# Quad transposes moved from TensorE and PSUM to DMA transposes of 16-bit planes, with a delayed join

A Trainium2 kernel in Tile, reviewed for correctness before it was run.

## The reference

~~~python
import jax, jax.numpy as jnp
from jax import lax
import numpy as np
D_MODEL = 2048
BATCH = 1
SEQ = 256
DEPTH = 1
N_HEADS_A = D_MODEL // 256
HEAD_DIM_A = 128
WIDTH_A = N_HEADS_A * HEAD_DIM_A
MOBA_BLOCK = 256
MOBA_TOPK = 3
Q_CHUNK = 128
SGU_WIDTH = D_MODEL // 2
SGU_GROUPS = 8
SGU_GROUP_DIM = SGU_WIDTH // SGU_GROUPS
SGU_CHUNK = 128
N_MEM = 256
N_HEADS_M = 4
HEAD_DIM_M = D_MODEL // 8
WIDTH_M = N_HEADS_M * HEAD_DIM_M
D_FF = -(-8 * D_MODEL // (3 * 256)) * 256
N_BRANCH = 3
W_IN_COLS = 3 * WIDTH_A + 2 * SGU_WIDTH + WIDTH_M + N_BRANCH * D_MODEL
SPLITS = [WIDTH_A, 2 * WIDTH_A, 3 * WIDTH_A, 3 * WIDTH_A + SGU_WIDTH,
          3 * WIDTH_A + 2 * SGU_WIDTH, 3 * WIDTH_A + 2 * SGU_WIDTH + WIDTH_M]
NEG_INF = -1e30
EPS = 1e-6
kernel_name = 'hybrid_moba_gmlp_memxattn_block'
def rmsnorm(x, g):
    xf = x.astype(jnp.float32)
    y = xf * lax.rsqrt(jnp.mean(xf * xf, axis=-1, keepdims=True) + EPS)
    return (y * g.astype(jnp.float32)).astype(x.dtype)
def alibi_slopes(n_heads):
    return 2.0 ** (-8.0 * jnp.arange(1, n_heads + 1, dtype=jnp.float32) / n_heads)
def moba_attention(q, k, v):
    B, H, S, dh = q.shape
    nb = -(-S // MOBA_BLOCK)
    pad = nb * MOBA_BLOCK - S
    kb = jnp.pad(k, ((0, 0), (0, 0), (0, pad), (0, 0))).reshape(B, H, nb, MOBA_BLOCK, dh)
    vb = jnp.pad(v, ((0, 0), (0, 0), (0, pad), (0, 0))).reshape(B, H, nb, MOBA_BLOCK, dh)
    slopes = alibi_slopes(H)
    q = q * dh ** -0.5
    kmean = jnp.mean(kb.astype(jnp.float32), axis=3)
    gate = jnp.einsum('bhtd,bhnd->bhtn', q.astype(jnp.float32), kmean)
    q_block = jnp.arange(S) // MOBA_BLOCK
    past = jnp.arange(nb)[None, :] < q_block[:, None]
    gate = jnp.where(past, gate, NEG_INF)
    n_sel = min(MOBA_TOPK, nb)
    _, sel = lax.top_k(gate, n_sel)
    nq = S // Q_CHUNK
    qc = jnp.moveaxis(q.reshape(B, H, nq, Q_CHUNK, dh), 2, 0)
    selc = jnp.moveaxis(sel.reshape(B, H, nq, Q_CHUNK, n_sel), 2, 0)
    bi = jnp.arange(B)[:, None, None, None]
    hi = jnp.arange(H)[None, :, None, None]
    def one_chunk(args):
        qi, si, c = args
        t = c * Q_CHUNK + jnp.arange(Q_CHUNK)
        own = (c * Q_CHUNK) // MOBA_BLOCK
        k_sel = kb[bi, hi, si]
        v_sel = vb[bi, hi, si]
        s_pos = si[..., None] * MOBA_BLOCK + jnp.arange(MOBA_BLOCK)
        sc_sel = jnp.einsum('bhqd,bhqnkd->bhqnk', qi, k_sel).astype(jnp.float32)
        dist_sel = (t[None, None, :, None, None] - s_pos).astype(jnp.float32)
        sc_sel = sc_sel - slopes[None, :, None, None, None] * dist_sel
        valid = jnp.arange(n_sel) < own
        sc_sel = jnp.where(valid[:, None], sc_sel, NEG_INF)
        k_own = lax.dynamic_index_in_dim(kb, own, axis=2, keepdims=False)
        v_own = lax.dynamic_index_in_dim(vb, own, axis=2, keepdims=False)
        o_pos = own * MOBA_BLOCK + jnp.arange(MOBA_BLOCK)
        dist_own = (t[:, None] - o_pos[None, :]).astype(jnp.float32)
        sc_own = jnp.einsum('bhqd,bhkd->bhqk', qi, k_own).astype(jnp.float32)
        sc_own = jnp.where(dist_own >= 0, sc_own - slopes[None, :, None, None] * dist_own, NEG_INF)
        sc = jnp.concatenate([sc_sel.reshape(B, H, Q_CHUNK, n_sel * MOBA_BLOCK), sc_own], axis=-1)
        p = jax.nn.softmax(sc, axis=-1).astype(v.dtype)
        p_sel = p[..., :n_sel * MOBA_BLOCK].reshape(B, H, Q_CHUNK, n_sel, MOBA_BLOCK)
        p_own = p[..., n_sel * MOBA_BLOCK:]
        return (jnp.einsum('bhqnk,bhqnkd->bhqd', p_sel, v_sel)
                + jnp.einsum('bhqk,bhkd->bhqd', p_own, v_own))
    out = lax.map(one_chunk, (qc, selc, jnp.arange(nq)))
    return jnp.moveaxis(out, 0, 2).reshape(B, H, S, dh)
def spatial_gating(u, v, g, w_s, b_s):
    B, S, _ = u.shape
    u = jax.nn.gelu(u)
    v = rmsnorm(jax.nn.gelu(v), g)
    nc = S // SGU_CHUNK
    vc = v.reshape(B, nc, SGU_CHUNK, SGU_GROUPS, SGU_GROUP_DIM)
    w = w_s * jnp.tril(jnp.ones((SGU_CHUNK, SGU_CHUNK), dtype=w_s.dtype))
    mixed = jnp.einsum('gts,bnsgc->bntgc', w, vc) + b_s.T[None, None, :, :, None]
    return u * mixed.reshape(B, S, SGU_WIDTH)
def memory_attention(qm, km, vm):
    sc = jnp.einsum('bshd,bmhd->bhsm', qm, km).astype(jnp.float32) * HEAD_DIM_M ** -0.5
    p = jax.nn.softmax(sc, axis=-1).astype(vm.dtype)
    return jnp.einsum('bhsm,bmhd->bshd', p, vm)
def setup_inputs(seed: int = 0) -> dict:
    key = jax.random.key(seed)
    ks = jax.random.split(key, 20)
    f32 = jnp.float32
    def nrm(k, shape, fan_in):
        return jax.random.normal(k, shape, f32) * fan_in ** -0.5
    def gain(k, shape):
        return 1.0 + 0.01 * jax.random.normal(k, shape, f32)
    return {
        'x': jax.random.normal(ks[0], (BATCH, SEQ, D_MODEL), f32),
        'mem': jax.random.normal(ks[1], (BATCH, N_MEM, D_MODEL), f32),
        'g_mix': gain(ks[2], (DEPTH, D_MODEL)),
        'w_in': nrm(ks[3], (DEPTH, D_MODEL, W_IN_COLS), D_MODEL),
        'gq_a': gain(ks[4], (DEPTH, HEAD_DIM_A)),
        'gk_a': gain(ks[5], (DEPTH, HEAD_DIM_A)),
        'g_sgu': gain(ks[6], (DEPTH, SGU_WIDTH)),
        'w_sgu': nrm(ks[7], (DEPTH, SGU_GROUPS, SGU_CHUNK, SGU_CHUNK), SGU_CHUNK),
        'b_sgu': gain(ks[8], (DEPTH, SGU_GROUPS, SGU_CHUNK)),
        'gq_m': gain(ks[9], (DEPTH, HEAD_DIM_M)),
        'gk_m': gain(ks[10], (DEPTH, HEAD_DIM_M)),
        'g_mem': gain(ks[11], (DEPTH, D_MODEL)),
        'w_mem_kv': nrm(ks[12], (DEPTH, D_MODEL, 2 * WIDTH_M), D_MODEL),
        'w_branch': nrm(ks[13], (DEPTH, N_BRANCH, WIDTH_A, D_MODEL), WIDTH_A),
        'w_out': nrm(ks[14], (DEPTH, D_MODEL, D_MODEL), D_MODEL),
        'g_ffn': gain(ks[15], (DEPTH, D_MODEL)),
        'w_gate_up': nrm(ks[16], (DEPTH, D_MODEL, 2 * D_FF), D_MODEL),
        'w_down': nrm(ks[17], (DEPTH, D_FF, D_MODEL), D_FF),
    }
def reference(x, mem, g_mix, w_in, gq_a, gk_a, g_sgu, w_sgu, b_sgu, gq_m, gk_m, g_mem,
              w_mem_kv, w_branch, w_out, g_ffn, w_gate_up, w_down):
    B, S, _ = x.shape
    M = mem.shape[1]
    for l in range(DEPTH):
        h = rmsnorm(x, g_mix[l])
        z = h @ w_in[l]
        qa, ka, va, ub, vb, qm, gates = jnp.split(z, SPLITS, axis=-1)
        qa = rmsnorm(qa.reshape(B, S, N_HEADS_A, HEAD_DIM_A), gq_a[l]).transpose(0, 2, 1, 3)
        ka = rmsnorm(ka.reshape(B, S, N_HEADS_A, HEAD_DIM_A), gk_a[l]).transpose(0, 2, 1, 3)
        va = va.reshape(B, S, N_HEADS_A, HEAD_DIM_A).transpose(0, 2, 1, 3)
        ya = moba_attention(qa, ka, va).transpose(0, 2, 1, 3).reshape(B, S, WIDTH_A)
        yb = spatial_gating(ub, vb, g_sgu[l], w_sgu[l], b_sgu[l])
        kvm = rmsnorm(mem, g_mem[l]) @ w_mem_kv[l]
        km, vm = jnp.split(kvm, 2, axis=-1)
        km = rmsnorm(km.reshape(B, M, N_HEADS_M, HEAD_DIM_M), gk_m[l])
        vm = vm.reshape(B, M, N_HEADS_M, HEAD_DIM_M)
        qm = rmsnorm(qm.reshape(B, S, N_HEADS_M, HEAD_DIM_M), gq_m[l])
        ym = memory_attention(qm, km, vm).reshape(B, S, WIDTH_M)
        ga, gb, gm = jnp.split(jax.nn.sigmoid(gates), N_BRANCH, axis=-1)
        merged = (ga * (ya @ w_branch[l, 0]) + gb * (yb @ w_branch[l, 1])
                  + gm * (ym @ w_branch[l, 2]))
        x = x + merged @ w_out[l]
        hf = rmsnorm(x, g_ffn[l])
        gt, up = jnp.split(hf @ w_gate_up[l], 2, axis=-1)
        x = x + (jax.nn.silu(gt) * up) @ w_down[l]
    return x
_first_inputs = setup_inputs
def setup_inputs(seed=0):
    import zlib
    import numpy as np
    out = dict(_first_inputs(seed))
    spreads = {}
    factors = {'g_mix': 8.0,
     'gq_a': 8.0,
     'gk_a': 8.0,
     'g_sgu': 8.0,
     'b_sgu': 8.0,
     'gq_m': 8.0,
     'gk_m': 8.0,
     'g_mem': 8.0,
     'g_ffn': 8.0}
    for name, (base, spread) in spreads.items():
        noise = np.random.default_rng([zlib.crc32(name.encode()), seed]).standard_normal(out[name].shape)
        drawn = base * np.exp(spread * noise) if base else spread * noise
        out[name] = __import__('jax').numpy.asarray(drawn.astype(out[name].dtype))
    for name, factor in factors.items():
        out[name] = (out[name] * factor).astype(out[name].dtype)
    return out
_narrow_inputs = setup_inputs
def setup_inputs(seed=0):
    out = dict(_narrow_inputs(seed))
    wider = {'gq_a': 5.14,
     'gk_a': 4.36,
     'g_sgu': 8.7,
     'b_sgu': 6.76,
     'gq_m': 4.72,
     'gk_m': 4.47,
     'g_mem': 4.82,
     'g_ffn': 5.66}
    for name, times in wider.items():
        mean = out[name].mean()
        out[name] = (mean + times * (out[name] - mean)).astype(out[name].dtype)
    return out
_drawn_inputs = setup_inputs
def setup_inputs(seed=0):
    import zlib
    import numpy as np
    out = dict(_drawn_inputs(seed))
    spreads = {}
    factors = {}
    for name, (base, spread) in spreads.items():
        noise = np.random.default_rng([zlib.crc32(name.encode()), seed]).standard_normal(out[name].shape)
        drawn = base * np.exp(spread * noise) if base else spread * noise
        out[name] = __import__('jax').numpy.asarray(drawn.astype(out[name].dtype))
    for name, factor in factors.items():
        out[name] = (out[name] * factor).astype(out[name].dtype)
    return out
~~~

## The kernel before

This version passed the check below.

~~~python
import math
from collections import deque
from contextlib import ExitStack
import concourse.bass as bass
import concourse.tile as tile
from concourse import mybir
from concourse._compat import with_exitstack
F32 = mybir.dt.float32
F32R = mybir.dt.float32r
AF = mybir.ActivationFunctionType
ALU = mybir.AluOpType
AX = mybir.AxisListType
P = 128
S = 256
NT = S // P
D = 2048
KD = D // P
NC = 512
HA = 8
HM = 4
WA = 1024
DFF = 5632
NFF = DFF // NC
EPS = 1e-6
COL_Q, COL_K, COL_V, COL_U, COL_VB, COL_QM, COL_G = 0, 1024, 2048, 3072, 4096, 5120, 6144
NK = 2
GAIN_NAMES = ["g_mem", "g_mix", "g_ffn", "gq_a", "gk_a", "gq_m", "gk_m", "b_sgu"]
GAINS = {"mem": 0, "mix": 16, "ffn": 32, "qa": 48, "ka": 49, "qm": 50, "km": 52, "b": 54}
NGAIN = 62
@with_exitstack
def hybrid_block(ctx: ExitStack, tc: tile.TileContext, x, xT, memr, memT_in, gains, g_sgu, w_sguT, w_in, w_mem_kv,
                 w_branch, w_out, w_gate_up, w_down, out):
    nc = tc.nc
    cp = ctx.enter_context(tc.tile_pool(name="cp", bufs=1))
    big = ctx.enter_context(tc.tile_pool(name="big", bufs=14))
    wk = ctx.enter_context(tc.tile_pool(name="wk", bufs=12))
    wr = ctx.enter_context(tc.tile_pool(name="wr", bufs=6))
    wsp = ctx.enter_context(tc.tile_pool(name="wsp", bufs=4))
    st = ctx.enter_context(tc.tile_pool(name="st", bufs=8))
    ps_acc = ctx.enter_context(tc.tile_pool(name="ps_acc", bufs=4, space=bass.MemoryType.PSUM))
    ps_tp = ctx.enter_context(tc.tile_pool(name="ps_tp", bufs=2, space=bass.MemoryType.PSUM))
    ps_sm = ctx.enter_context(tc.tile_pool(name="ps_sm", bufs=2, space=bass.MemoryType.PSUM))
    def bigt(shape, dtype=F32, nm="big"):
        return big.tile(shape, dtype, tag="big", name=nm)
    def quad(nm):
        return bigt([P, 2, 4, S], F32R, nm)
    def wkt(nm="wk"):
        return wk.tile([P, NC], F32, tag="wk", name=nm)
    def stt(n, nm="st"):
        return st.tile([P, 16], F32, tag="st", name=nm)[:, :n]
    def acct():
        return ps_acc.tile([P, NC], F32, tag="acc", name="acc")
    def tpt():
        return ps_tp.tile([P, NC], F32, tag="tp", name="tp")
    def smt():
        return ps_sm.tile([P, NC], F32, tag="sm", name="sm")
    def rawt():
        return wr.tile([P, NK * NC], F32, tag="raw", name="raw")
    gT = cp.tile([P, NGAIN], F32, name="gT")
    nc.scalar.dma_start(gT, gains)
    ident = cp.tile([P, P], F32, name="ident")
    nc.gpsimd.memset(ident, 0.0)
    nc.gpsimd.affine_select(out=ident, in_=ident, compare_op=ALU.not_equal, fill=1.0, base=0,
                            pattern=[[-1, P]], channel_multiplier=1)
    mhalf = cp.tile([P, 16], F32, name="mhalf")
    nc.vector.memset(mhalf, -0.5)
    warm = cp.tile([P, 16], F32, name="warm")
    nc.scalar.activation(warm, mhalf, AF.Copy)
    for nm, n, s in (("qa", 1, 128.0 ** -0.5), ("qm", 2, 256.0 ** -0.5), ("b", 8, 0.5)):
        o = GAINS[nm]
        nc.vector.tensor_scalar_mul(gT[:, o:o + n], gT[:, o:o + n], s)
    dist = cp.tile([P, 3 * P], F32, name="dist")
    nc.gpsimd.iota(dist[:, 0:P], pattern=[[-1, P]], base=0, channel_multiplier=1,
                   allow_small_or_imprecise_dtypes=True)
    nc.gpsimd.iota(dist[:, P:3 * P], pattern=[[-1, 2 * P]], base=P, channel_multiplier=1,
                   allow_small_or_imprecise_dtypes=True)
    nc.gpsimd.affine_select(out=dist[:, 0:P], in_=dist[:, 0:P], compare_op=ALU.is_ge, fill=1e33, base=0,
                            pattern=[[-1, P]], channel_multiplier=1)
    nc.gpsimd.affine_select(out=dist[:, P:3 * P], in_=dist[:, P:3 * P], compare_op=ALU.is_ge, fill=1e33, base=P,
                            pattern=[[-1, 2 * P]], channel_multiplier=1)
    def gcol(nm, i=0):
        return gT[:, GAINS[nm] + i:GAINS[nm] + i + 1]
    def rpow(dst, src):
        nc.gpsimd.tensor_tensor(out=dst, in0=src, in1=mhalf[:, :src.shape[1]], op=ALU.pow)
    later, clock = deque(), [0]
    def defer(f, units=1):
        later.append((clock[0] + units, f))
    def tick():
        clock[0] += 1
        if later and later[0][0] < clock[0]:
            later.popleft()[1]()
    def flush():
        while later:
            later.popleft()[1]()
    def split_evac(hi, lo, src, scale):
        if isinstance(scale, float):
            nc.scalar.activation(hi, src, AF.Copy, scale=scale)
        else:
            nc.scalar.activation(hi, src, AF.Identity, scale=scale)
        nc.vector.scalar_tensor_tensor(lo, src, scale, hi.bitcast(F32), op0=ALU.mult, op1=ALU.subtract)
    def split_w(raw, hi, lo):
        nc.scalar.activation(hi, raw, AF.Copy)
        nc.vector.tensor_tensor(out=lo, in0=raw, in1=hi.bitcast(F32), op=ALU.subtract)
    def unit_tiles():
        raw = rawt()
        hi = wsp.tile([P, NK, NC], F32R, tag="whi", name="whi")
        lo = wsp.tile([P, NK, NC], F32R, tag="wlo", name="wlo")
        return raw.rearrange("p (k n) -> p k n", k=NK), hi, lo
    def load_w(src):
        raw, hi, lo = unit_tiles()
        nc.sync.dma_start(raw, src.rearrange("p (k n) -> p k n", k=NK))
        split_w(raw, hi, lo)
        return hi, lo
    def product(src, quads, first=None, last=False):
        accs = [acct() for _ in range(NT)]
        nk = 4 * len(quads)
        def mms(k, t, hi, lo):
            q, i = quads[k // 4], k % NK
            a_hi = q[:, 0, k % 4, t * P:(t + 1) * P]
            a_lo = q[:, 1, k % 4, t * P:(t + 1) * P]
            nc.tensor.matmul(accs[t], a_hi, hi[:, i, :], start=(k == 0), stop=False)
            nc.tensor.matmul(accs[t], a_hi, lo[:, i, :], start=False, stop=False)
            nc.tensor.matmul(accs[t], a_lo, hi[:, i, :], start=False, stop=(k == nk - 1))
        if last:
            units = [load_w(src[u]) for u in range(nk // NK)]
            for t in range(NT):
                for k in range(nk):
                    mms(k, t, *units[k // NK])
            return accs
        for u in range(nk // NK):
            hi, lo = first(u, src[u]) if first else load_w(src[u])
            tick()
            for k in range(u * NK, (u + 1) * NK):
                for t in range(NT):
                    mms(k, t, hi, lo)
        return accs
    def quad_half(q, half, tiles, c0, scale):
        ps = tpt().rearrange("p (c s) -> p c s", c=2)
        for c in range(2):
            cc = c0 + (2 * half + c) * P
            for t in range(NT):
                nc.tensor.transpose(ps[:, c, t * P:(t + 1) * P], tiles[t][:, cc:cc + P], ident)
        if scale is None:
            split_evac(q[:, 0, 2 * half:2 * half + 2, :], q[:, 1, 2 * half:2 * half + 2, :], ps, 1.0)
        else:
            for c in range(2):
                ch = 2 * half + c
                split_evac(q[:, 0, ch, :], q[:, 1, ch, :], ps[:, c, :], scale(c0 // P + ch))
    def to_quad(nm, tiles, c0=0, scale=None):
        q = quad(nm)
        for half in range(2):
            defer(lambda half=half: quad_half(q, half, tiles, c0, scale))
        return q
    def quad_in(src, i, q, g):
        raw = rawt().rearrange("p (c s) -> p c s", c=4)
        nc.sync.dma_start(raw, src[:, 4 * i:4 * (i + 1), :])
        for c in range(4):
            split_evac(q[:, 0, c, :], q[:, 1, c, :], raw[:, c, :], gcol(g, 4 * i + c))
    def row_rstd(stats, r):
        mv = stt(2, "mv")
        nc.vector.bn_aggr(mv, stats)
        ms = stt(1, "ms")
        nc.vector.scalar_tensor_tensor(ms, mv[:, 0:1], mv[:, 0:1], mv[:, 1:2], op0=ALU.mult, op1=ALU.add)
        nc.vector.tensor_scalar_add(ms, ms, EPS)
        rpow(r, ms)
    def rows_rstd(src, nm):
        rs = [cp.tile([P, 1], F32, name=f"rstd_{nm}{t}") for t in range(NT)]
        def go(t):
            stats = st.tile([P, D // NC, 6], F32, tag="bn", name="bn", bufs=4)
            for h in range(2):
                raw = rawt()
                nc.sync.dma_start(raw, src[t * P:(t + 1) * P, h * 2 * NC:(h + 1) * 2 * NC])
                for c in range(2):
                    nc.vector.bn_stats(stats[:, 2 * h + c, :], raw[:, c * NC:(c + 1) * NC])
            row_rstd(stats, rs[t])
        for t in range(NT):
            defer(lambda t=t: go(t))
        return rs
    def head_norm(acc, rstd, hd):
        nh = NC // hd
        y = wkt("y")
        nc.scalar.activation(y, acc, AF.Identity, scale=rstd)
        sq = wkt("sq")
        nc.scalar.activation(sq, acc, AF.Square, scale=rstd)
        ss = stt(nh, "ss")
        nc.vector.tensor_reduce(out=ss, in_=sq.rearrange("p (h d) -> p h d", h=nh), axis=AX.X, op=ALU.add)
        nc.vector.tensor_scalar(ss, ss, 1.0 / hd, EPS, op0=ALU.mult, op1=ALU.add)
        r = stt(nh, "r")
        rpow(r, ss)
        y3 = y.rearrange("p (h d) -> p h d", h=nh)
        nc.vector.tensor_tensor(out=y3, in0=y3, in1=r[:, :, None].to_broadcast([P, nh, hd]), op=ALU.mult)
        return y
    def heads_T(dst, y, c0, t, hd, g):
        ps = tpt().rearrange("p (c s) -> p c s", c=4)
        for c in range(4):
            nc.tensor.transpose(ps[:, c, :], y[:, c * P:(c + 1) * P], ident)
        nj = hd // P
        for j in range(nj):
            nc.scalar.activation(dst[:, c0 + j:c0 + 4:nj, t * P:(t + 1) * P], ps[:, j:4:nj, :], AF.Identity,
                                 scale=gcol(g, j))
    def heads(dst, accs, rs, n, hd, g):
        for t in range(NT):
            y = head_norm(accs[t], rs[t], hd)
            defer(lambda y=y, t=t: heads_T(dst, y, 4 * n, t, hd, g), 2)
    memT = [quad("memT") for _ in range(4)]
    def first(u, src):
        if u:
            if u % 2 == 0:
                quad_in(memT_in, u // 2, memT[u // 2], "mem")
            return load_w(src)
        raw, hi, lo = unit_tiles()
        q, mraw = memT[0], rawt().rearrange("p (c s) -> p c s", c=4)
        src = src.rearrange("p (k n) -> p k n", k=NK)
        nc.sync.dma_start(mraw[:, 0, :], memT_in[:, 0, :])
        nc.sync.dma_start(raw[:, 0, :], src[:, 0, :])
        nc.sync.dma_start(raw[:, 1, :], src[:, 1, :])
        nc.sync.dma_start(mraw[:, 1:4, :], memT_in[:, 1:4, :])
        for c in range(4):
            split_evac(q[:, 0, c, :], q[:, 1, c, :], mraw[:, c, :], gcol("mem", c))
            if c < NK:
                split_w(raw[:, c, :], hi[:, c, :], lo[:, c, :])
        return hi, lo
    kmT = bigt([P, 2 * HM, S], F32, "kmT")
    vm = bigt([P, NT, WA], F32, "vm")
    hT = [quad("hT") for _ in range(4)]
    accs = product(w_mem_kv[0], memT, first=first)
    rstd_m = rows_rstd(memr, "m")
    defer(lambda: heads(kmT, accs, rstd_m, 0, 256, "km"))
    accs1 = product(w_mem_kv[1], memT)
    heads(kmT, accs1, rstd_m, 1, 256, "km")
    for i in range(4):
        defer(lambda i=i: quad_in(xT, i, hT[i], "mix"))
    rstd = rows_rstd(x, "x")
    for n in range(2):
        vaccs = product(w_mem_kv[2 + n], memT)
        for t in range(NT):
            nc.scalar.activation(vm[:, t, n * NC:(n + 1) * NC], vaccs[t], AF.Identity, scale=rstd_m[t])
    flush()
    qmT = bigt([P, 2 * HM, S], F32, "qmT")
    for n in range(2):
        accs = product(w_in[COL_QM // NC + n], hT)
        heads(qmT, accs, rstd, n, 256, "qm")
    def softmax_rows(sc, parts):
        n = len(parts)
        mx, sm, rs = stt(n, "mx"), stt(n, "sum"), stt(n, "rs")
        for i, (a, b) in enumerate(parts):
            nc.vector.tensor_reduce(out=mx[:, i:i + 1], in_=sc[:, a:b], axis=AX.X, op=ALU.max, negate=True)
        for i, (a, b) in enumerate(parts):
            nc.scalar.activation(sc[:, a:b], sc[:, a:b], AF.Exp, bias=mx[:, i:i + 1], accum_out=sm[:, i:i + 1])
        nc.vector.reciprocal(rs, sm)
        for i, (a, b) in enumerate(parts):
            nc.vector.tensor_scalar_mul(sc[:, a:b], sc[:, a:b], rs[:, i:i + 1])
    def pipelined(n, stages):
        for step in range(n + len(stages) - 1):
            for i, f in enumerate(stages):
                if 0 <= step - i < n:
                    defer(lambda f=f, j=step - i: f(j))
    yM = [quad("yM") for _ in range(2)]
    sc_m, pT_m = {}, {}
    def mem_scores(h):
        ps = smt()
        for t in range(NT):
            for j in range(2):
                nc.tensor.matmul(ps[:, t * S:(t + 1) * S], qmT[:, 2 * h + j, t * P:(t + 1) * P],
                                 kmT[:, 2 * h + j, :], start=(j == 0), stop=(j == 1))
        sc_m[h] = sc = wkt("sc")
        nc.scalar.activation(sc, ps, AF.Copy)
        softmax_rows(sc, [(0, S), (S, 2 * S)])
    def mem_turn(h):
        sc = sc_m.pop(h)
        pt = tpt().rearrange("p (m s) -> p m s", m=2)
        for m in range(2):
            for t in range(NT):
                nc.tensor.transpose(pt[:, m, t * P:(t + 1) * P], sc[:, t * S + m * P:t * S + (m + 1) * P], ident)
        pT_m[h] = pT = wkt("pT").rearrange("p (m s) -> p m s", m=2)
        nc.vector.tensor_copy(pT, pt)
    def mem_values(h):
        pT = pT_m.pop(h)
        pv = smt().rearrange("p (j s) -> p j s", j=2)
        for j in range(2):
            for m in range(2):
                nc.tensor.matmul(pv[:, j, :], vm[:, m, h * 256 + j * P:h * 256 + (j + 1) * P], pT[:, m, :],
                                 start=(m == 0), stop=(m == 1))
        q, c = yM[h // 2], 2 * (h % 2)
        split_evac(q[:, 0, c:c + 2, :], q[:, 1, c:c + 2, :], pv, 1.0)
    pipelined(HM, (mem_scores, mem_turn, mem_values))
    qT = bigt([P, HA, S], F32, "qT")
    kT = bigt([P, HA, S], F32, "kT")
    va = bigt([P, NT, WA], F32, "va")
    for dst, col, g in ((qT, COL_Q, "qa"), (kT, COL_K, "ka")):
        for n in range(2):
            accs = product(w_in[col // NC + n], hT)
            heads(dst, accs, rstd, n, P, g)
    for n in range(2):
        accs = product(w_in[COL_V // NC + n], hT)
        for t in range(NT):
            nc.scalar.activation(va[:, t, n * NC:(n + 1) * NC], accs[t], AF.Identity, scale=rstd[t])
    yA = [quad("yA") for _ in range(2)]
    sc_a, pT_a = {}, {}
    def scores(h):
        ps = smt()
        nc.tensor.matmul(ps[:, 0:P], qT[:, h, 0:P], kT[:, h, 0:P], start=True, stop=True)
        nc.tensor.matmul(ps[:, P:3 * P], qT[:, h, P:S], kT[:, h, :], start=True, stop=True)
        sc_a[h] = sc = wkt("sc")
        nc.vector.scalar_tensor_tensor(sc[:, :3 * P], dist, -(2.0 ** (-8.0 * (h + 1) / HA)), ps[:, :3 * P],
                                       op0=ALU.mult, op1=ALU.add)
        softmax_rows(sc, [(0, P), (P, 3 * P)])
    def turn(h):
        sc = sc_a.pop(h)
        pt = tpt()
        for b in range(3):
            nc.tensor.transpose(pt[:, b * P:(b + 1) * P], sc[:, b * P:(b + 1) * P], ident)
        pT_a[h] = pT = wkt("pT")
        nc.vector.tensor_copy(pT[:, :3 * P], pt[:, :3 * P])
    def values(h):
        pT = pT_a.pop(h)
        pv = smt()[:, :S]
        nc.tensor.matmul(pv, va[:, 0, h * P:(h + 1) * P], pT[:, 0:S], start=True, stop=False)
        nc.tensor.matmul(pv[:, P:S], va[:, 1, h * P:(h + 1) * P], pT[:, S:S + P], start=False, stop=True)
        q, c = yA[h // 4], h % 4
        split_evac(q[:, 0, c, :], q[:, 1, c, :], pv, 1.0)
    pipelined(HA, (scores, turn, values))
    wsT = bigt([P, 8, P], F32, "wsT")
    nc.sync.dma_start(wsT, w_sguT)
    nc.gpsimd.affine_select(out=wsT, in_=wsT, compare_op=ALU.is_ge, fill=0.0, base=0,
                            pattern=[[0, 8], [1, P]], channel_multiplier=-1)
    g_bc = bigt([P, WA], F32, "g_bc")
    nc.sync.dma_start(g_bc, g_sgu.to_broadcast([P, WA]))
    C0 = math.sqrt(2.0 / math.pi)
    def gelu2(dst, acc, rs):
        y = wkt("y")
        nc.scalar.activation(y, acc, AF.Identity, scale=rs)
        sq = wkt("sq")
        nc.scalar.activation(sq, acc, AF.Square, scale=rs)
        nc.vector.tensor_scalar(sq, sq, 0.044715, 1.0, op0=ALU.mult, op1=ALU.add)
        nc.vector.tensor_tensor(out=sq, in0=sq, in1=y, op=ALU.mult)
        nc.scalar.activation(sq, sq, AF.Tanh, scale=C0)
        nc.vector.scalar_tensor_tensor(dst, sq, 1.0, y, op0=ALU.add, op1=ALU.mult)
    vb = bigt([P, NT, WA], F32, "vb")
    ss_v = [cp.tile([P, 2], F32, name=f"ssv{t}") for t in range(NT)]
    for n in range(2):
        accs = product(w_in[COL_VB // NC + n], hT)
        for t in range(NT):
            v2 = vb[:, t, n * NC:(n + 1) * NC]
            gelu2(v2, accs[t], rstd[t])
            sq = wkt("sq")
            nc.scalar.activation(sq, v2, AF.Square, accum_out=ss_v[t][:, n:n + 1])
    for t in range(NT):
        r = stt(2, "rv")
        nc.vector.tensor_tensor(out=r[:, 0:1], in0=ss_v[t][:, 0:1], in1=ss_v[t][:, 1:2], op=ALU.add)
        nc.vector.tensor_scalar(r[:, 0:1], r[:, 0:1], 0.25 / WA, EPS, op0=ALU.mult, op1=ALU.add)
        rpow(r[:, 1:2], r[:, 0:1])
        nc.vector.tensor_scalar_mul(r[:, 1:2], r[:, 1:2], 0.25)
        nc.vector.scalar_tensor_tensor(vb[:, t, :], vb[:, t, :], r[:, 1:2], g_bc, op0=ALU.mult, op1=ALU.mult)
    ub = bigt([P, NT, WA], F32, "ub")
    yB = [None, None]
    def mix(n, t):
        ps = smt()
        for c in range(4):
            g = 4 * n + c
            nc.tensor.matmul(ps[:, c * P:(c + 1) * P], wsT[:, g, :], vb[:, t, g * P:(g + 1) * P],
                             start=True, stop=True)
        for c in range(4):
            g = 4 * n + c
            u = ub[:, t, g * P:(g + 1) * P]
            nc.vector.scalar_tensor_tensor(u, ps[:, c * P:(c + 1) * P], gcol("b", g), u, op0=ALU.add, op1=ALU.mult)
    for n in range(2):
        accs = product(w_in[COL_U // NC + n], hT)
        for t in range(NT):
            gelu2(ub[:, t, n * NC:(n + 1) * NC], accs[t], rstd[t])
        for t in range(NT):
            defer(lambda n=n, t=t: mix(n, t), 2)
        yB[n] = to_quad("yB", [ub[:, t, :] for t in range(NT)], n * NC)
    mT = []
    for n in range(D // NC):
        gates = []
        for b in range(3):
            accs = product(w_in[(COL_G + b * D) // NC + n], hT)
            gs = []
            for t in range(NT):
                g = wkt("gate")
                nc.scalar.activation(g, accs[t], AF.Sigmoid, scale=rstd[t])
                gs.append(g)
            gates.append(gs)
        if n == 0:
            flush()
        for i, (b, yq) in enumerate(((0, yA), (2, yM), (1, yB))):
            accs = product(w_branch[b, n], yq)
            for t in range(NT):
                nc.vector.tensor_tensor(out=gates[b][t], in0=accs[t], in1=gates[b][t], op=ALU.mult)
                if i:
                    nc.vector.tensor_tensor(out=gates[0][t], in0=gates[0][t], in1=gates[b][t], op=ALU.add)
        mT.append(to_quad("mT", gates[0]))
    xr = [bigt([P, D], F32, f"xr{t}") for t in range(NT)]
    for t in range(NT):
        nc.sync.dma_start(xr[t], x[t * P:(t + 1) * P, :])
    x2T = []
    bn2 = [st.tile([P, D // NC, 6], F32, tag="bn", name="bn", bufs=4) for _ in range(NT)]
    for n in range(D // NC):
        accs = product(w_out[n], mT)
        for t in range(NT):
            xc = xr[t][:, n * NC:(n + 1) * NC]
            nc.vector.tensor_tensor(out=xc, in0=xc, in1=accs[t], op=ALU.add)
            nc.vector.bn_stats(bn2[t][:, n, :], xc)
        x2T.append(to_quad("x2T", xr, n * NC, lambda ch: gcol("ffn", ch)))
    rstd2 = [cp.tile([P, 1], F32, name=f"rstd2_{t}") for t in range(NT)]
    for t in range(NT):
        row_rstd(bn2[t], rstd2[t])
    groups = [range(0, 3), range(3, 6), range(6, 9), range(9, NFF)]
    for gi, grp in enumerate(groups):
        actT = []
        for j in grp:
            accs = product(w_gate_up[j], x2T)
            gs = []
            for t in range(NT):
                g = wkt("g")
                nc.scalar.activation(g, accs[t], AF.Sigmoid, scale=rstd2[t])
                nc.vector.scalar_tensor_tensor(g, accs[t], rstd2[t], g, op0=ALU.mult, op1=ALU.mult)
                gs.append(g)
            accs = product(w_gate_up[NFF + j], x2T)
            for t in range(NT):
                nc.vector.scalar_tensor_tensor(gs[t], accs[t], rstd2[t], gs[t], op0=ALU.mult, op1=ALU.mult)
            actT.append(to_quad("actT", gs))
        u0 = 4 * grp[0] // NK
        for n in range(D // NC):
            end = gi == len(groups) - 1
            accs = product(w_down[n, u0:u0 + 4 * len(grp) // NK], actT, last=end and n == D // NC - 1)
            for t in range(NT):
                xc = xr[t][:, n * NC:(n + 1) * NC]
                for h in (range(2) if end and n == D // NC - 1 else (slice(None),)):
                    h = h if isinstance(h, slice) else slice(h * S, (h + 1) * S)
                    nc.vector.tensor_tensor(out=xc[:, h], in0=xc[:, h], in1=accs[t][:, h], op=ALU.add)
                    if end:
                        nc.sync.dma_start(out[t * P:(t + 1) * P, n * NC:(n + 1) * NC][:, h], xc[:, h])
    flush()
def kernel(**inputs):
    import numpy as _np
    import concourse.bacc as _bacc
    import concourse.tile as _tile
    from concourse import mybir as _mybir
    from concourse.bass_utils import run_bass_kernel_spmd as _run
    def columns(a):
        return a.reshape(-1, P).T
    def turned(a):
        return a.reshape(S, KD, P).transpose(2, 1, 0)
    def units(w):
        k, n = w.shape
        return w.reshape(k // (NK * P), NK, P, n // NC, NC).transpose(3, 0, 2, 1, 4).reshape(
            n // NC, k // (NK * P), P, NK * NC)
    a = {k: _np.asarray(v) for k, v in inputs.items()}
    ins = {
        "x": a["x"][0],
        "xT": turned(a["x"][0]),
        "mem": a["mem"][0],
        "memT": turned(a["mem"][0]),
        "gains": _np.concatenate([columns(a[nm][0]) for nm in GAIN_NAMES], axis=1),
        "g_sgu": a["g_sgu"],
        "w_sguT": a["w_sgu"][0].transpose(2, 0, 1),
        "w_in": units(a["w_in"][0]),
        "w_mem_kv": units(a["w_mem_kv"][0]),
        "w_branch": _np.stack([units(w) for w in a["w_branch"][0]]),
        "w_out": units(a["w_out"][0]),
        "w_gate_up": units(a["w_gate_up"][0]),
        "w_down": units(a["w_down"][0]),
    }
    nc = _bacc.Bacc("TRN2", target_bir_lowering=False, num_devices=1)
    arrays, args = {}, []
    for name, v in ins.items():
        v = _np.ascontiguousarray(v)
        arrays[f"in_{name}_dram"] = v
        args.append(nc.dram_tensor(f"in_{name}_dram", v.shape, _mybir.dt.from_np(v.dtype), kind="ExternalInput").ap())
    args.append(nc.dram_tensor("out_0_dram", (S, D), _mybir.dt.float32, kind="ExternalOutput").ap())
    with _tile.TileContext(nc) as tc:
        hybrid_block(tc, *args)
    r = _run(nc, [arrays], core_ids=[0])
    return r.results[0]["out_0_dram"].reshape(1, S, D)
~~~

## The change

The change takes the fp32 transposes that build the matmul operand quads off TensorE. Each 512-column block is viewed as uint16 and de-interleaved into low and high planes on VectorE. The planes are turned by crossbar DMA transposes on the sync queue. ScalarE then interleaves them back into fp32, and the usual hi/lo split follows. The join is deferred four units so that the DMAs finish behind the weight products, which frees TensorE time and the `tp` PSUM banks.

~~~diff
--- before.py
+++ after.py
@@ -6,8 +6,9 @@
 from concourse import mybir
 from concourse._compat import with_exitstack
 F32 = mybir.dt.float32
 F32R = mybir.dt.float32r
+U16 = mybir.dt.uint16
 AF = mybir.ActivationFunctionType
 ALU = mybir.AluOpType
 AX = mybir.AxisListType
 P = 128
@@ -36,8 +37,9 @@
     wk = ctx.enter_context(tc.tile_pool(name="wk", bufs=12))
     wr = ctx.enter_context(tc.tile_pool(name="wr", bufs=6))
     wsp = ctx.enter_context(tc.tile_pool(name="wsp", bufs=4))
     st = ctx.enter_context(tc.tile_pool(name="st", bufs=8))
+    tr = ctx.enter_context(tc.tile_pool(name="tr", bufs=2))
     ps_acc = ctx.enter_context(tc.tile_pool(name="ps_acc", bufs=4, space=bass.MemoryType.PSUM))
     ps_tp = ctx.enter_context(tc.tile_pool(name="ps_tp", bufs=2, space=bass.MemoryType.PSUM))
     ps_sm = ctx.enter_context(tc.tile_pool(name="ps_sm", bufs=2, space=bass.MemoryType.PSUM))
     def bigt(shape, dtype=F32, nm="big"):
@@ -133,24 +135,26 @@
             for k in range(u * NK, (u + 1) * NK):
                 for t in range(NT):
                     mms(k, t, hi, lo)
         return accs
-    def quad_half(q, half, tiles, c0, scale):
-        ps = tpt().rearrange("p (c s) -> p c s", c=2)
-        for c in range(2):
-            cc = c0 + (2 * half + c) * P
-            for t in range(NT):
-                nc.tensor.transpose(ps[:, c, t * P:(t + 1) * P], tiles[t][:, cc:cc + P], ident)
-        if scale is None:
-            split_evac(q[:, 0, 2 * half:2 * half + 2, :], q[:, 1, 2 * half:2 * half + 2, :], ps, 1.0)
-        else:
-            for c in range(2):
-                ch = 2 * half + c
-                split_evac(q[:, 0, ch, :], q[:, 1, ch, :], ps[:, c, :], scale(c0 // P + ch))
-    def to_quad(nm, tiles, c0=0, scale=None):
+    def to_quad(nm, tiles, c0=0, scale=None, wait=4):
         q = quad(nm)
-        for half in range(2):
-            defer(lambda half=half: quad_half(q, half, tiles, c0, scale))
+        turned = tr.tile([P, 2, 4, S], U16, tag="tr", name="turned")
+        for t in range(NT):
+            planes = wk.tile([P, 2, NC], U16, tag="wk", name="planes")
+            words = tiles[t][:, c0:c0 + NC].bitcast(U16).rearrange("p (n h) -> p h n", h=2)
+            nc.vector.tensor_copy(planes, words)
+            for h in range(2):
+                nc.sync.dma_start_transpose(turned[:, h, :, t * P:(t + 1) * P], planes[:, h, :])
+        def join():
+            v = tr.tile([P, 4, S], F32, tag="v", name="v", bufs=1)
+            nc.scalar.activation(v.bitcast(U16).rearrange("p c (s h) -> p h c s", h=2), turned, AF.Copy)
+            if scale is None:
+                split_evac(q[:, 0, :, :], q[:, 1, :, :], v, 1.0)
+            else:
+                for c in range(4):
+                    split_evac(q[:, 0, c, :], q[:, 1, c, :], v[:, c, :], scale(c0 // P + c))
+        defer(join, wait)
         return q
     def quad_in(src, i, q, g):
         raw = rawt().rearrange("p (c s) -> p c s", c=4)
         nc.sync.dma_start(raw, src[:, 4 * i:4 * (i + 1), :])
~~~

## The check

The check is the build for the chip, then a run in the instruction-level simulator with its race detector on. The run must end, and the outputs must be finite and agree with the reference within bounds. The ways it can end:

A. it passes
B. a data race: two accesses to the same memory (SBUF, PSUM or DRAM) that nothing orders, a PSUM bank conflict among them
C. a semaphore race: a wait that different increments can meet, or an increment or clear that is not ordered with a wait and can change what the wait sees
D. deadlock or hang: instructions wait on each other for ever, whether the build finds the cycle, the simulator stops, or the run times out
E. NaN or inf turns up in an output or on the way
F. wrong values: finite, but they differ from the reference by more than the check allows
G. a read of memory that was never written or still holds another tile's data, or an access out of bounds
H. the build refuses the kernel: no space, an operand or instruction that the hardware rules do not allow, or a check of the builder such as low-precision accumulation
I. the chip stops the program with an error

## The review, before the run

**Order of `join` against the matmuls that read the quad.** `to_quad` returns `q` at once, and only `join` writes it. `defer(join, wait)` stores `clock + 4`. `tick` pops when `later[0][0] < clock[0]`, so `join` runs at the fifth tick. `product` ticks once per unit, before that unit's matmuls. Each consumer of a freshly made quad needs checking:

- `mT[3]` in `product(w_out[0], mT)`: 8 units, first used at k=12 (u=6), joined at u=4. Safe.
- `x2T[3]` in `product(w_gate_up[0], x2T)`: the same numbers. Safe.
- `actT[2]` in the groups of three: 6 units, first used at k=8 (u=4), joined by the u=4 tick just before those matmuls. Safe with nothing to spare.
- `actT[1]` in the last group, `range(9, NFF)` with NFF=11: two quads, `nk`=8, 4 units. The quad is used at k=4..7 (u=2, 3). The four ticks bring the clock to c+4, and `c+4 < c+4` is false, so `join` is not emitted. It comes at the first tick of the n=1 product.

All eight k=4..7 steps of `product(w_down[0, 18:22], actT)`, four k for two t, therefore read a quad with no earlier write in program order. No `flush()` stands between. The old halves, at one unit each, came at u=1 and u=2, in time for k=4 and k=6. Tile cannot repair this, because dependencies follow code order and the slot is given at the first write. The bytes there belong to an earlier `big` tile or to none.

**Source read against deferred `mix`.** In the yB loop, `defer(lambda n=n, t=t: mix(n, t), 2)` updates `ub` in place. Formerly the transposes were queued behind it. Now `nc.vector.tensor_copy(planes, words)` is emitted at the call, before either `mix`. Tile orders `mix` after the copy as a write after read. `yB` therefore holds twice gelu(u), without the spatial mix or `b_sgu`. With gains near 8 this is a large finite error, a second certain fault. It shows only in the final comparison.

**Other sources.** `gates[0]`, `xr` and `gs` are complete in code order before their `to_quad` calls. Later additions to `xr` follow the copy.

**Layout.** The plane view `"p (n h) -> p h n"` takes the low and high halfword of each word. The transpose writes `turned[p, h, c, t*128+s]`, and the join's `"p c (s h) -> p h c s"` puts the halves back in the same order. `scale(c0 // P + c)` selects the same gain column as before.

**Numerics.** uint16 values pass exactly through both copies, so the turned words are bit-exact.

**Slots.** `turned` has two buffers and is drained by `join` within eight ticks on the long products. `v` has one buffer, which only serialises joins. `planes` is 2048 bytes, equal to the other `wk` tiles, and is released after its transposes. The order of first writes under `big` is otherwise as before.

**Space.** The four large pools take 196608 bytes per partition. `tr` adds 12288, `st` about 896 and `cp` about 2700, near 212480 in all. The Trainium skill's SBUF page gives about 208 KiB usable, or 212992. It fits, narrowly.

**DMA transposes.** All are on the sync queue, one stream, which meets the serialisation rule on the Trainium skill's DMA page. The dtype is 2 bytes, partitions are 128, and destination offsets are multiples of 256 bytes. Whether the builder accepts uint16 and the three-dimensional destination is not shown by any line, so a refusal is possible.

**PSUM and semaphores.** `tp` only loses users. All semaphores come from Tile.

The least trust goes to `wait=4` against the four-unit `w_down` product. It should surface before any comparison of values, as a read of a tile not yet written. A slot deadlock at build is the next most likely form of the same fault.

A 1, B 2, C 1, D 12, E 3, F 17, G 48, H 15, I 1

Forecast: G

## The result

The version read memory that it had not written, or went out of bounds.

~~~text
RuntimeError: Attempt to read data for sbuf tensor actT_11639 (id: 2025) accessed memory that's potentially conflicting with
  - actT_7783 (line 46, id: 1369)
~~~

## The repair

A later version passed the same check. Against the failing version:

~~~diff
--- before.py
+++ after.py
@@ -139,12 +139,13 @@
     def to_quad(nm, tiles, c0=0, scale=None, wait=4):
         q = quad(nm)
         turned = tr.tile([P, 2, 4, S], U16, tag="tr", name="turned")
-        for t in range(NT):
-            planes = wk.tile([P, 2, NC], U16, tag="wk", name="planes")
-            words = tiles[t][:, c0:c0 + NC].bitcast(U16).rearrange("p (n h) -> p h n", h=2)
-            nc.vector.tensor_copy(planes, words)
-            for h in range(2):
-                nc.sync.dma_start_transpose(turned[:, h, :, t * P:(t + 1) * P], planes[:, h, :])
+        def turn_planes():
+            for t in range(NT):
+                planes = wk.tile([P, 2, NC], U16, tag="wk", name="planes")
+                words = tiles[t][:, c0:c0 + NC].bitcast(U16).rearrange("p (n h) -> p h n", h=2)
+                nc.vector.tensor_copy(planes, words)
+                for h in range(2):
+                    nc.sync.dma_start_transpose(turned[:, h, :, t * P:(t + 1) * P], planes[:, h, :])
         def join():
             v = tr.tile([P, 4, S], F32, tag="v", name="v", bufs=1)
             nc.scalar.activation(v.bitcast(U16).rearrange("p c (s h) -> p h c s", h=2), turned, AF.Copy)
@@ -153,6 +154,7 @@
             else:
                 for c in range(4):
                     split_evac(q[:, 0, c, :], q[:, 1, c, :], v[:, c, :], scale(c0 // P + c))
+        defer(turn_planes)
         defer(join, wait)
         return q
     def quad_in(src, i, q, g):
@@ -411,8 +413,8 @@
     for t in range(NT):
         row_rstd(bn2[t], rstd2[t])
     groups = [range(0, 3), range(3, 6), range(6, 9), range(9, NFF)]
-    for gi, grp in enumerate(groups):
-        actT = []
+    def hidden(grp):
+        quads = []
         for j in grp:
             accs = product(w_gate_up[j], x2T)
             gs = []
@@ -424,18 +426,27 @@
             accs = product(w_gate_up[NFF + j], x2T)
             for t in range(NT):
                 nc.vector.scalar_tensor_tensor(gs[t], accs[t], rstd2[t], gs[t], op0=ALU.mult, op1=ALU.mult)
-            actT.append(to_quad("actT", gs))
+            quads.append(to_quad("actT", gs))
+        return quads
+    def back(grp, actT):
         u0 = 4 * grp[0] // NK
+        end = grp is groups[-1]
         for n in range(D // NC):
-            end = gi == len(groups) - 1
-            accs = product(w_down[n, u0:u0 + 4 * len(grp) // NK], actT, last=end and n == D // NC - 1)
+            fin = end and n == D // NC - 1
+            accs = product(w_down[n, u0:u0 + 4 * len(grp) // NK], actT, last=fin)
             for t in range(NT):
                 xc = xr[t][:, n * NC:(n + 1) * NC]
-                for h in (range(2) if end and n == D // NC - 1 else (slice(None),)):
-                    h = h if isinstance(h, slice) else slice(h * S, (h + 1) * S)
+                for h in (slice(0, S), slice(S, NC)) if fin else (slice(None),):
                     nc.vector.tensor_tensor(out=xc[:, h], in0=xc[:, h], in1=accs[t][:, h], op=ALU.add)
                     if end:
                         nc.sync.dma_start(out[t * P:(t + 1) * P, n * NC:(n + 1) * NC][:, h], xc[:, h])
+    held = None
+    for grp in groups:
+        quads = hidden(grp)
+        if held:
+            back(*held)
+        held = (grp, quads)
+    back(*held)
     flush()
 def kernel(**inputs):
     import numpy as _np
~~~

## Which parts matter

Each of these was run through the same check:

- only the part of the repair at lines 142 to 147 (from `for t in range(NT):`) of the failing version: was refused by the build ("  line 478, in kernel: with _tile.TileContext(nc) as tc:")
- the repair without its part at lines 156 to 156 (from `defer(join, wait)`) of the failing version: was refused by the build ("  line 487, in kernel: with _tile.TileContext(nc) as tc:")
- the repair without its part at lines 439 to 439 (from `flush()`) of the failing version: produced NaN or inf ("output 0 (1, 256, 2048): relative error nan (under 2e-2 is asked for); farthest at (0, 0, 0): nan for -43.91193389892578; 524288 of 524288 elements are not finite")

## Why

**The fault.** `to_quad` hands out `q` at once, but the only write of `q` is in `join`, queued by `defer(join, wait)` with `wait=4`. `tick` pops the head only when `later[0][0] < clock[0]`. A join queued at clock c therefore needs clock c+5, which is the fifth tick. Except with `last=True`, `product` ticks once per unit, just before that unit's matmuls.

The last group is `range(9, NFF)`, two quads. `product(w_down[n, ...], actT)` then has `nk` = 8 and four units, with no tick between `to_quad("actT", gs)` and it. Its ticks at n=0 bring the clock to c+1, c+2, c+3 and c+4. The test `c+4 < c+4` is false, so `join` is not emitted in this product.

Yet k=4..7, in units 2 and 3, read the second quad. That is four k for two t with three matmuls each, 24 matmuls. The write is emitted only at the first tick of the n=1 product, later in code order than these reads.

Tile orders accesses in code order, so nothing makes the matmuls wait for `join`. It makes `join` follow them. The message fits: an `actT` tile is read while its bytes still belong to an earlier `actT` tile, whose line 46 is `return big.tile(...)`.

Groups of three escape. They have six units, so `join` comes at u=4, just before the third quad is read at k=8. The products after `mT[3]` and `x2T[3]` have eight units and read those quads only from u=6 on.

**What removes it.** By the tick count, splitting the loop into `hidden` and `back`, driven by `held`, cures it. `hidden` of the next group runs before `back` of the held one. For the last group, `back` of `groups[2]` comes first, with four products of six units, or 24 ticks. The last join is emitted at u=4 of the first of these, well before `back(*held)` reads the quad. The order itself is put right, so this does not merely silence the check.

**What does not.** `turn_planes` with `defer(turn_planes)` leaves the join's tick unchanged: it pops at the second tick and `join` still at the fifth. By that count the old loop order would fail the same way even with this part whole (not run).

This part addresses a second fault, in `yB`. The failing version copied `ub` into `planes` before the deferred `mix` updated it. The queue is first in, first out, so the repair puts both `mix` calls ahead of `turn_planes`. No run shows the wrong values alone.

The renaming to `fin` and the rewritten slices change nothing here.

**What the part runs settle.** Little. Two of them define `turn_planes` but never queue it, so `turned` has no writer, and the build refused both. The third drops the `held` driver, so neither `hidden` nor `back` is called and `out` is never written. All 524288 elements are then not finite. No run had the reordering without the deferral, or the complete deferral with the old loop order.

The evidence also does not show how an address was resolved for a tile read ahead of its first write, nor which trip `actT_7783` belongs to.

## On a chip

Yes, by the code: the matmuls would multiply whatever the slot held instead of the new activations, so output columns 0 to 511 would be wrong, with nothing in the code to report it. The `yB` fault would be wrong on a chip as well. No chip run is shown for either.

## The review in hindsight

The review was right, and for the right reason. The deciding step was counting ticks against units for each consumer: "The four ticks bring the clock to c+4, and `c+4 < c+4` is false, so `join` is not emitted." It separated the two-quad group from the three-quad groups, which are safe with nothing to spare, and named the kind of failure the tool then reported.

It also found that `planes` copies `ub` before `mix`. The repair removes that, but no run isolates it, so "a second certain fault" rests on code order alone.

The doubt about whether the builder accepts uint16 and a three-dimensional transpose destination is closed by the repair, which keeps both and passes.

## What to carry to other kernels

When a write is put on a delayed queue, count its pop tick against the first read for every consumer, and take the shortest trip first; a remainder group can be too short where full groups just fit. Count the extra tick that a strict comparison adds: here the join pops at the fifth tick, while the first read of its quad comes right after the third, so a non-strict test would still have been too late. Also check what moves the other way: a read emitted at once that used to be queued behind an in-place update now sees the old data. Tile orders accesses as the code emits them, so it cannot repair a read emitted before its write.
